# A change to a kernel

A Trainium2 kernel in Tile. Each change is traced through the code before it is run; then its result is given, and at the end why.

## The inputs

From the reference program:

~~~python
D_MODEL = 1024
BATCH = 1
SEQ = 2048
DEPTH = 1
GRID_W = 64
CTX_LEN = 256
D_MIX = D_MODEL
D_ATTN = D_MIX // 2
D_POOL = D_MIX - D_ATTN
MLA_HEADS = 4
QK_NOPE_DIM = 128
QK_ROPE_DIM = 64
QK_HEAD_DIM = QK_NOPE_DIM + QK_ROPE_DIM
V_HEAD_DIM = D_ATTN // MLA_HEADS
Q_LORA_RANK = 256
KV_LORA_RANK = 128
ROPE_AXIS_DIM = QK_ROPE_DIM // 2
ROPE_BASE = 10000.0
POOL_WINDOWS = (2, 4, 8, 16)
POOL_GROUPS = len(POOL_WINDOWS)
POOL_GROUP_DIM = D_POOL // POOL_GROUPS
Q_BLOCK = 128
NORM_EPS = 1e-6
OFF_CQ = 0
OFF_CKV = OFF_CQ + Q_LORA_RANK
OFF_KR = OFF_CKV + KV_LORA_RANK
OFF_GA = OFF_KR + QK_ROPE_DIM
OFF_PIN = OFF_GA + D_ATTN
OFF_GP = OFF_PIN + D_POOL
D_IN_PROJ = OFF_GP + D_POOL
kernel_name = "hymba_mla_pool_adaln_prefix"
_drawn_inputs = setup_inputs
def setup_inputs(seed: int = 0) -> dict:
    key = jax.random.key(seed)
    ks = jax.random.split(key, 20)
    f32 = jnp.float32
    nrm = lambda k, shape, s: jax.random.normal(k, shape, f32) * s
    return {
        "x": nrm(ks[0], (BATCH, SEQ, D_MODEL), 1.0),
        "c": nrm(ks[1], (BATCH, D_MODEL), 1.0),
        "ctx": nrm(ks[2], (BATCH, CTX_LEN, D_MODEL), 1.0),
        "c_ctx": nrm(ks[3], (D_MODEL,), 1.0),
        "w_mod": nrm(ks[4], (DEPTH, D_MODEL, 3 * D_MODEL), 0.5 * D_MODEL ** -0.5),
        "b_mod": nrm(ks[5], (DEPTH, 3 * D_MODEL), 0.02),
        "norm_g": 1.0 + nrm(ks[6], (DEPTH, D_MODEL), 0.1),
        "w_in": nrm(ks[7], (DEPTH, D_MODEL, D_IN_PROJ), D_MODEL ** -0.5),
        "q_lora_g": 1.0 + nrm(ks[8], (DEPTH, Q_LORA_RANK), 0.1),
        "w_uq": nrm(ks[9], (DEPTH, Q_LORA_RANK, MLA_HEADS * QK_HEAD_DIM), Q_LORA_RANK ** -0.5),
        "kv_lora_g": 1.0 + nrm(ks[10], (DEPTH, KV_LORA_RANK), 0.1),
        "w_ukv": nrm(ks[11], (DEPTH, KV_LORA_RANK, MLA_HEADS * (QK_NOPE_DIM + V_HEAD_DIM)), KV_LORA_RANK ** -0.5),
        "q_norm_g": 1.0 + nrm(ks[12], (DEPTH, QK_HEAD_DIM), 0.1),
        "k_norm_g": 1.0 + nrm(ks[13], (DEPTH, QK_HEAD_DIM), 0.1),
        "w_pool": nrm(ks[14], (DEPTH, POOL_GROUPS, POOL_GROUP_DIM, POOL_GROUP_DIM), POOL_GROUP_DIM ** -0.5),
        "pool_scale": 1.0 + nrm(ks[15], (DEPTH, D_POOL), 0.1),
        "w_out": nrm(ks[16], (DEPTH, D_MIX, D_MODEL), D_MIX ** -0.5),
    }
def setup_inputs(seed=0):
    import zlib
    import numpy as np
    out = dict(_drawn_inputs(seed))
    spreads = {}
    factors = {'ctx': 8.0,
     'c_ctx': 8.0,
     'b_mod': 5.518,
     'norm_g': 2.944,
     'q_lora_g': 8.0,
     'w_uq': 4.885,
     'kv_lora_g': 8.0,
     'q_norm_g': 8.0,
     'k_norm_g': 8.0,
     'pool_scale': 4.402}
    for name, (base, spread) in spreads.items():
        noise = np.random.default_rng([zlib.crc32(name.encode()), seed]).standard_normal(out[name].shape)
        drawn = base * np.exp(spread * noise) if base else spread * noise
        out[name] = __import__('jax').numpy.asarray(drawn.astype(out[name].dtype))
    for name, factor in factors.items():
        out[name] = (out[name] * factor).astype(out[name].dtype)
    return out
~~~

## The kernel

This version passes the check below.

~~~python
from contextlib import ExitStack
import concourse.bass as bass
import concourse.tile as tile
from concourse import mybir
from concourse.masks import make_identity
from concourse._compat import with_exitstack
F32 = mybir.dt.float32
F32R = mybir.dt.float32r
AF = mybir.ActivationFunctionType
ALU = mybir.AluOpType
AX = mybir.AxisListType
S, L, D = 2048, 256, 1024
KT = D // 128
H = 4
DN, DR, DV = 128, 64, 128
DQK = DN + DR
QR = 256
NTOK = 448
HB = 256
NKEY = L + S
NJ = NKEY // 128
EPS = 1e-6
SCALE = DQK ** -0.5
KW, VW = 768, 1152
CHUNKS = ((0, 512), (512, 512), (1024, 512), (1536, 512), (2048, 256))
G_A, G_PIN, G_P = 448, 960, 1472
@with_exitstack
def tile_hybrid_block(ctx: ExitStack, tc: tile.TileContext, x, c, cx, c_ctx, w_mod, b_mod, norm_g,
                      w_in, q_lora_g, w_uq, kv_lora_g, w_ukv, q_norm_g, k_norm_g, w_pool,
                      pool_scale, w_out, rope_t, edge_t, out):
    nc = tc.nc
    x, cx, out = x[0], cx[0], out[0]
    w_mod, w_in, w_uq, w_ukv, w_pool, w_out = (w[0] for w in (w_mod, w_in, w_uq, w_ukv, w_pool, w_out))
    b_mod, norm_g, q_lora_g, kv_lora_g = b_mod[0], norm_g[0], q_lora_g[0], kv_lora_g[0]
    q_norm_g, k_norm_g, pool_scale, c = q_norm_g[0], k_norm_g[0], pool_scale[0], c[0]
    cst = ctx.enter_context(tc.tile_pool(name="cst", bufs=1))
    sb = ctx.enter_context(tc.tile_pool(name="sb", bufs=1))
    sm = ctx.enter_context(tc.tile_pool(name="sm", bufs=3))
    ps = ctx.enter_context(tc.tile_pool(name="ps", bufs=1, space=bass.MemoryType.PSUM))
    dr = ctx.enter_context(tc.tile_pool(name="dr", bufs=1, space=bass.MemoryType.DRAM))
    BUFS = {"W": 5, "B": 8, "M": 6, "T": 10, "U": 5}
    PBUFS = {"A": 5, "X": 2, "O": 1}
    uid = [0]
    def nm(s):
        uid[0] += 1
        return f"{s}{uid[0]}"
    def st(tag, shape, dt=F32):
        return sb.tile([128] + list(shape), dt, tag=tag, bufs=BUFS[tag], name=nm(tag))
    def pt(tag, cols=512):
        return ps.tile([128, cols], F32, tag=tag, bufs=PBUFS[tag], name=nm("p" + tag))
    def small(n, tag):
        return sm.tile([128, n], F32, tag=tag, name=nm(tag))
    def split(src, hi, lo):
        nc.scalar.activation(out=hi, in_=src, func=AF.Copy)
        nc.vector.tensor_tensor(out=lo, in0=src, in1=hi.bitcast(F32), op=ALU.subtract)
    def rsqrt_mean(ssq, n, k, tag):
        t = small(k, tag + "m")
        nc.vector.tensor_scalar(out=t, in0=ssq, scalar1=1.0 / n, scalar2=EPS, op0=ALU.mult, op1=ALU.add)
        r = small(k, tag + "r")
        nc.gpsimd.tensor_tensor(out=r, in0=t, in1=nhalf[:, :k], op=ALU.pow)
        return r
    kd = dr.tile([H, 3, 128, 3, KW], F32, name="kd")
    vd = dr.tile([H, 2, 128, 2, VW], F32, name="vd")
    qd = dr.tile([H, 128, S], F32, name="qd")
    qrd = dr.tile([2, 128, S], F32, name="qrd")
    gad = dr.tile([H, 128, S], F32, name="gad")
    brd = dr.tile([2, H, 128, S], F32, name="brd")
    gated = dr.tile([D], F32, name="gated")
    rvd = dr.tile([16, 512], F32, name="rvd")
    ident = cst.tile([128, 128], F32, name="ident")
    make_identity(nc, ident)
    nhalf = cst.tile([128, 8], F32, name="nhalf")
    nc.vector.memset(nhalf, -0.5)
    junk = cst.tile([128, D], mybir.dt.bfloat16, name="junk")
    ones = cst.tile([128, 1], F32, name="ones")
    nc.vector.memset(ones, 1.0)
    def to_cols(vecs, name):
        rows = st("T", [128])
        n = 0
        for v in vecs:
            k = v.shape[0] // 128
            nc.sync.dma_start(out=rows[n:n + k, :], in_=v.rearrange("(a b) -> a b", b=128))
            n += k
        p = pt("X")
        nc.tensor.transpose(p[:, :n], rows[0:n, :], ident[0:n, 0:n])
        col = cst.tile([128, n], F32, name=name)
        nc.vector.tensor_copy(out=col, in_=p[:, :n])
        return col
    ccol = to_cols((c, c_ctx), "ccol")
    sc = cst.tile([128, 16], F32, name="sc")
    nc.scalar.activation(out=sc, in_=ccol, func=AF.Silu)
    half_src = {"c": (cx, 0)}
    for i in range(8):
        half_src[i] = (x, i * HB)
    xt = {}
    def load_x(hf):
        src, t0 = half_src[hf]
        t = st("B", [2, D])
        xt[hf] = t
        for k in range(2):
            nc.sync.dma_start(out=t[:, k], in_=src[t0 + k * 128:t0 + (k + 1) * 128, :])
            ssq = small(1, "xs")
            nc.scalar.activation(out=junk, in_=t[:, k], func=AF.Square, accum_out=ssq)
            r = rsqrt_mean(ssq, D, 1, "x")
            nc.vector.tensor_scalar(out=t[:, k], in0=t[:, k], scalar1=r, scalar2=None, op0=ALU.mult)
    scv = sc.rearrange("p (s k) -> p k s", k=KT)
    mcols = []
    for part in (1, 0):
        mp = [pt("A") for _ in range(2)]
        for k2 in range(KT // 2):
            wr = st("B", [2, D])
            nc.sync.dma_start(out=wr, in_=w_mod[k2 * 256:(k2 + 1) * 256, part * D:(part + 1) * D].rearrange("(k p) n -> p k n", p=128))
            for kk in range(2):
                k = 2 * k2 + kk
                for n in range(2):
                    nc.tensor.matmul(mp[n][0:2, :], lhsT=scv[:, k, :], rhs=wr[:, kk, n * 512:(n + 1) * 512],
                                     start=(k == 0), stop=(k == KT - 1))
        if part:
            load_x(0)
        mrow = st("M", [D])
        nc.scalar.copy(out=mrow[0:2, 0:512], in_=mp[0][0:2, :])
        nc.vector.tensor_copy(out=mrow[0:2, 512:1024], in_=mp[1][0:2, :])
        mc = pt("X")
        mcv = mc[:, 0:16].rearrange("p (k s) -> p k s", s=2)
        for k in range(KT):
            nc.tensor.transpose(mcv[:, k, :], mrow[0:2, k * 128:(k + 1) * 128], ident[0:2, 0:2])
        if part:
            col = to_cols((norm_g, b_mod, q_lora_g, kv_lora_g, q_norm_g[0:128], k_norm_g[0:128], pool_scale), "col")
            normc, bmc = col[:, 0:8], col[:, 8:32]
            qlc, kvlc, psc = col[:, 32:34], col[:, 34:35], col[:, 37:41]
        modc = cst.tile([128, KT, 2], F32, name=f"modc{part}")
        nc.vector.tensor_tensor(out=modc, in0=mcv, in1=bmc[:, part * 8:part * 8 + 8].unsqueeze(2).broadcast_to([128, KT, 2]),
                                op=ALU.add)
        mcols.append(modc)
    ac, shc = cst.tile([128, KT, 2], F32, name="ac"), mcols[1]
    nc.vector.scalar_tensor_tensor(out=ac, in0=mcols[0], scalar=1.0, in1=normc.unsqueeze(2).broadcast_to([128, KT, 2]),
                                   op0=ALU.add, op1=ALU.mult)
    FORDER = [(f, g) for g in range(H) for f in (G_PIN, G_P, G_A)]
    wq = []
    def load_w(n):
        f, g = FORDER[n % 12]
        raw = st("M", [KT, 128])
        nc.sync.dma_start(out=raw, in_=w_in[:, f + g * 128:f + (g + 1) * 128].rearrange("(k p) n -> p k n", p=128))
        w = st("B", [2, KT, 128], F32R)
        split(raw, w[:, 0], w[:, 1])
        wq.append(w)
    load_w(0)
    load_x(1)
    wth = [st("B", [2304], F32R) for _ in range(2)]
    wtl = st("W", [4608], F32R)
    wtok = [[w[:, 0:1792].rearrange("p (k n) -> p k n", k=4) for w in wth],
            [wtl[:, i * 1792:(i + 1) * 1792].rearrange("p (k n) -> p k n", k=4) for i in range(2)]]
    ukv = [[w[:, 1792:2304] for w in wth], [wtl[:, 3584 + i * 512:4096 + i * 512] for i in range(2)]]
    for kk in range(4):
        raw = st("M", [2, NTOK])
        nc.sync.dma_start(out=raw, in_=w_in[kk * 256:(kk + 1) * 256, 0:NTOK].rearrange("(k p) n -> p k n", p=128))
        k0 = kk % 2 * 2
        split(raw, wtok[0][kk // 2][:, k0:k0 + 2, :], wtok[1][kk // 2][:, k0:k0 + 2, :])
    uw_ = st("W", [4608], F32R)
    uq = [uw_[:, i * 1536:(i + 1) * 1536].rearrange("p (k n) -> p k n", k=2) for i in range(2)]
    wp_ = st("M", [2, H, 128], F32R)
    wph, wpl = wp_[:, 0], wp_[:, 1]
    raw = st("M", [H, 128])
    nc.sync.dma_start(out=raw, in_=w_pool.rearrange("g c d -> c g d"))
    split(raw, wph, wpl)
    raw = st("M", [H * 256])
    nc.sync.dma_start(out=raw, in_=w_ukv)
    nc.vector.tensor_scalar(out=raw, in0=raw, scalar1=kvlc, scalar2=None, op0=ALU.mult)
    for i in range(2):
        split(raw[:, i * 512:(i + 1) * 512], ukv[0][i], ukv[1][i])
    for k in range(2):
        raw = st("M", [H * DQK])
        nc.sync.dma_start(out=raw, in_=w_uq[k * 128:(k + 1) * 128, :])
        nc.vector.tensor_scalar(out=raw, in0=raw, scalar1=qlc[:, k:k + 1], scalar2=None, op0=ALU.mult)
        split(raw, uq[0][:, k, :], uq[1][:, k, :])
    gqk = cst.tile([128, 1], F32, name="gqk")
    nc.vector.tensor_tensor(out=gqk, in0=col[:, 35:36], in1=col[:, 36:37], op=ALU.mult)
    edge = cst.tile([128, 4, 16], F32, name="edge")
    nc.sync.dma_start(out=edge, in_=edge_t.partition_broadcast(128))
    gr = cst.tile([128, 2, 2, DR], F32, name="gr")
    for i, g in ((0, q_norm_g), (1, k_norm_g)):
        nc.sync.dma_start(out=gr[:, i, 0], in_=g[DN:].partition_broadcast(128))
        a, b = (gr[:, i, j].rearrange("p (a b c) -> p a b c", a=2, b=2) for j in range(2))
        for j in range(2):
            nc.vector.tensor_copy(out=b[:, :, j], in_=a[:, :, 1 - j])
    kg = gr[:, 1, 0]
    hT = {}
    def prod(hf):
        if hf not in xt:
            load_x(hf)
        t = xt.pop(hf)
        si = 1 if hf == "c" else 0
        hw = st("W", [2, KT, HB], F32R)
        hi, lo = hw[:, 0], hw[:, 1]
        hT[hf] = (hi, lo)
        for k2 in range(KT // 2):
            p = pt("X")
            pv = p.rearrange("p (k n) -> p k n", k=2)
            for kk in range(2):
                for k in range(2):
                    kt = k2 * 2 + kk
                    nc.tensor.transpose(pv[:, kk, k * 128:(k + 1) * 128], t[:, k, kt * 128:(kt + 1) * 128], ident)
            h = st("T", [2, HB])
            for kk in range(2):
                kt = k2 * 2 + kk
                nc.vector.tensor_scalar(out=h[:, kk, :], in0=pv[:, kk, :], scalar1=ac[:, kt, si:si + 1],
                                        scalar2=shc[:, kt, si:si + 1], op0=ALU.mult, op1=ALU.add)
            split(h, hi[:, k2 * 2:k2 * 2 + 2, :], lo[:, k2 * 2:k2 * 2 + 2, :])
            yield
    def tok(hf, k):
        hi, lo = hT[hf]
        is_c = hf == "c"
        c0 = QR if is_c else 0
        if not is_c:
            cs = st("U", [2, DR])
            nc.sync.dma_start(out=cs, in_=rope_t[hf * 2 + k])
            tab = st("U", [4, DR])
            nc.gpsimd.tensor_tensor(out=tab.rearrange("p (a b) d -> p a b d", a=2), in0=gr,
                                    in1=cs.unsqueeze(1).broadcast_to([128, 2, 2, DR]), op=ALU.mult)
        if True:
            j = k if is_c else 2 + hf * 2 + k
            t0 = 0 if is_c else hf * HB + k * 128
            ksl = slice(k * 128, (k + 1) * 128)
            p = pt("A")
            n = 0
            for kt in range(KT):
                wh, wl = (w[kt // 4][:, kt % 4, c0:NTOK] for w in wtok)
                for a, b in ((hi, wh), (hi, wl), (lo, wh)):
                    nc.tensor.matmul(p[:, c0:NTOK], lhsT=a[:, kt, ksl], rhs=b, start=(n == 0), stop=(n == 23))
                    n += 1
            u = st("T", [NTOK])
            nc.scalar.copy(out=u[:, c0:NTOK], in_=p[:, c0:NTOK])
            ssq = small(3, "us")
            for i, (a, b) in enumerate(((0, 256), (256, 384), (384, 448))):
                if i or not is_c:
                    nc.scalar.activation(out=junk[:, a:b], in_=u[:, a:b], func=AF.Square, accum_out=ssq[:, i:i + 1])
            rkv = rsqrt_mean(ssq[:, 1:2], 128, 1, "kv")
            nc.vector.tensor_scalar(out=u[:, 256:384], in0=u[:, 256:384], scalar1=rkv, scalar2=None, op0=ALU.mult)
            kr = sm.tile([128, DR], F32, tag="krp", bufs=2, name=nm("kr"))
            if is_c:
                nc.gpsimd.tensor_tensor(out=kr, in0=u[:, 384:448], in1=kg, op=ALU.mult)
            else:
                rq = rsqrt_mean(ssq[:, 0:1], QR, 1, "cq")
                nc.vector.tensor_scalar(out=u[:, 0:256], in0=u[:, 0:256], scalar1=rq, scalar2=None, op0=ALU.mult)
                kr2 = sm.tile([128, DR], F32, tag="krq", bufs=2, name=nm("kr2"))
                nc.gpsimd.tensor_tensor(out=kr, in0=u[:, 384:448], in1=tab[:, 2, :], op=ALU.mult)
                uv = u[:, 384:448].rearrange("p (a b c) -> p a b c", a=2, b=2)
                sv = tab[:, 3, :].rearrange("p (a b c) -> p a b c", a=2, b=2)
                kv2 = kr2.rearrange("p (a b c) -> p a b c", a=2, b=2)
                for b in range(2):
                    nc.gpsimd.tensor_tensor(out=kv2[:, :, b, :], in0=uv[:, :, 1 - b, :], in1=sv[:, :, b, :], op=ALU.mult)
                nc.gpsimd.tensor_tensor(out=kr, in0=kr, in1=kr2, op=ALU.add)
            yield
            first = 2 if is_c else 0
            tp = pt("X")
            for i in range(first, 3):
                nc.tensor.transpose(tp[:, i * 128:(i + 1) * 128], u[:, i * 128:(i + 1) * 128], ident)
            lh, ll = st("T", [3, 128], F32R), st("T", [3, 128], F32R)
            tv = tp[:, 0:384].rearrange("p (i n) -> p i n", i=3)
            split(tv[:, first:], lh[:, first:], ll[:, first:])
            yield
            kvp = [pt("A") for _ in range(2)]
            for b in range(2):
                for n, (a, w) in enumerate(((lh, 0), (lh, 1), (ll, 0))):
                    nc.tensor.matmul(kvp[b], lhsT=a[:, 2, :], rhs=ukv[w][b],
                                     start=(n == 0), stop=(n == 2))
            sk = small(H, "sk")
            vh, vl = st("T", [H, 128], F32R), st("T", [H, 128], F32R)
            kn = st("T", [H, 128])
            krs = st("U", [H, DR])
            for b in range(2):
                v4 = kvp[b].rearrange("p (h n) -> p h n", h=2)
                for i in range(2):
                    nc.scalar.activation(out=junk[:, 0:128], in_=v4[:, i, 0:128], func=AF.Square,
                                         accum_out=sk[:, 2 * b + i:2 * b + i + 1])
                split(v4[:, :, 128:256], vh[:, 2 * b:2 * b + 2, :], vl[:, 2 * b:2 * b + 2, :])
            nc.vector.tensor_scalar(out=sk, in0=sk, scalar1=ssq[:, 2:3], scalar2=None, op0=ALU.add)
            rk = rsqrt_mean(sk, DQK, H, "k")
            for b in range(2):
                v4 = kvp[b].rearrange("p (h n) -> p h n", h=2)
                nc.vector.tensor_tensor(out=kn[:, 2 * b:2 * b + 2, :], in0=v4[:, :, 0:128],
                                        in1=rk[:, 2 * b:2 * b + 2].unsqueeze(2).broadcast_to([128, 2, 128]),
                                        op=ALU.mult)
            nc.vector.tensor_tensor(out=krs, in0=kr.unsqueeze(1).broadcast_to([128, H, DR]),
                                    in1=rk.unsqueeze(2).broadcast_to([128, H, DR]), op=ALU.mult)
            kt_, ksl2 = j // 6, slice((j % 6) * 128, (j % 6 + 1) * 128)
            vt_, vsl = j // 9, slice((j % 9) * 128, (j % 9 + 1) * 128)
            nc.sync.dma_start(out=vd[:, vt_, :, 0, vsl].rearrange("h p n -> p h n"), in_=vh.bitcast(F32))
            nc.sync.dma_start(out=vd[:, vt_, :, 1, vsl].rearrange("h p n -> p h n"), in_=vl.bitcast(F32))
            if not is_c:
                qs = st("M", [H, DQK])
                qsf = qs.rearrange("p h n -> p (h n)")
                sqq = small(H, "sq")
                for b in range(2):
                    qp = pt("A")
                    n = 0
                    for i in range(2):
                        for a, w in ((lh, 0), (lh, 1), (ll, 0)):
                            nc.tensor.matmul(qp[:, 0:384], lhsT=a[:, i, :], rhs=uq[w][:, i, b * 384:(b + 1) * 384],
                                             start=(n == 0), stop=(n == 5))
                            n += 1
                    nc.scalar.copy(out=qsf[:, b * 384:(b + 1) * 384], in_=qp[:, 0:384])
                for h in range(H):
                    nc.scalar.activation(out=junk[:, 0:DQK], in_=qs[:, h, :], func=AF.Square, accum_out=sqq[:, h:h + 1])
                rq = rsqrt_mean(sqq, DQK, H, "q")
                nc.vector.tensor_tensor(out=qs, in0=qs, in1=rq.unsqueeze(2).broadcast_to([128, H, DQK]), op=ALU.mult)
                m1 = st("U", [H, DR])
                m2 = st("U", [H, DR])
                nc.gpsimd.tensor_tensor(out=m1, in0=qs[:, :, DN:], in1=tab[:, 0:1, :].broadcast_to([128, H, DR]),
                                        op=ALU.mult)
                for a in range(2):
                    for b in range(2):
                        o = a * 32 + b * 16
                        s = DN + a * 32 + (1 - b) * 16
                        nc.gpsimd.tensor_tensor(out=m2[:, :, o:o + 16], in0=qs[:, :, s:s + 16],
                                                in1=tab[:, 1:2, o:o + 16].broadcast_to([128, H, 16]), op=ALU.mult)
                nc.gpsimd.tensor_tensor(out=m1, in0=m1, in1=m2, op=ALU.add)
            yield
            tp = pt("X")
            for h in range(H):
                nc.tensor.transpose(tp[:, h * 128:(h + 1) * 128], kn[:, h, :], ident)
            kh, kl = st("T", [H, 128], F32R), st("T", [H, 128], F32R)
            khf, tpf = kh.rearrange("p h n -> p (h n)"), kl.rearrange("p h n -> p (h n)")
            nc.scalar.activation(out=khf, in_=tp, func=AF.Identity, scale=gqk)
            nc.vector.scalar_tensor_tensor(out=tpf, in0=tp, scalar=gqk, in1=khf.bitcast(F32),
                                           op0=ALU.mult, op1=ALU.subtract)
            nc.sync.dma_start(out=kd[:, kt_, :, 0, ksl2].rearrange("h p n -> p h n"), in_=kh.bitcast(F32))
            nc.sync.dma_start(out=kd[:, kt_, :, 1, ksl2].rearrange("h p n -> p h n"), in_=kl.bitcast(F32))
            tp = pt("X")
            for i in range(2):
                nc.tensor.transpose(tp[:, i * 128:(i + 1) * 128],
                                    krs[:, 2 * i:2 * i + 2, :].rearrange("p h n -> p (h n)"), ident)
            rh, rl = st("U", [2, 128], F32R), st("U", [2, 128], F32R)
            split(tp[:, 0:256].rearrange("p (i n) -> p i n", i=2), rh, rl)
            for b in range(2):
                for r, t in ((0, rh), (64, rl)):
                    nc.sync.dma_start(out=kd[b::2, kt_, r:r + 64, 2, ksl2].rearrange("h p n -> p h n"),
                                      in_=t[b * 64:(b + 1) * 64].bitcast(F32))
            if is_c:
                return
            tp = pt("X")
            for h in range(H):
                nc.tensor.transpose(tp[:, h * 128:(h + 1) * 128], qs[:, h, 0:DN], ident)
            qo = st("T", [H, 128])
            nc.scalar.copy(out=qo.rearrange("p h n -> p (h n)"), in_=tp)
            nc.sync.dma_start(out=qd[:, :, t0:t0 + 128].rearrange("h p n -> p h n"), in_=qo)
            tp = pt("X")
            for i in range(2):
                nc.tensor.transpose(tp[:, i * 128:(i + 1) * 128],
                                    m1[:, 2 * i:2 * i + 2, :].rearrange("p h n -> p (h n)"), ident)
            qro = st("U", [2, 128])
            nc.vector.tensor_copy(out=qro, in_=tp[:, 0:256].rearrange("p (i n) -> p i n", i=2))
            nc.sync.dma_start(out=qrd[:, :, t0:t0 + 128].rearrange("h p n -> p h n"), in_=qro)
    pinc = cst.tile([128, H, 16], F32, name="pinc")
    nc.vector.memset(pinc, 0.0)
    gpc = cst.tile([128, H, 8], F32, name="gpc")
    nc.vector.memset(gpc, 0.0)
    def feat_mm(n, halves, got):
        if n + 1 < 48:
            load_w(n + 1)
        w = wq.pop(0)
        p = pt("A")
        for i, hf in enumerate(halves):
            hi, lo = hT[hf]
            m = 0
            for kt in range(KT):
                for a, b in ((0, hi), (0, lo), (1, hi)):
                    nc.tensor.matmul(p[:, i * HB:(i + 1) * HB], lhsT=w[:, a, kt, :], rhs=b[:, kt, :],
                                     start=(m == 0), stop=(m == 23))
                    m += 1
            if i == 0:
                yield
        got.append(p)
    def feat(b):
        halves = (2 * b, 2 * b + 1)
        t0 = b * 512
        last = t0 + 512 == S
        o0 = max(t0 - 8, 0)
        o1 = S if last else t0 + 504
        a, e = o0 - t0 + 16, o1 - t0 + 16
        for g in range(H):
            got = []
            pin = st("T", [536])
            nc.gpsimd.tensor_copy(out=pin[:, 0:16], in_=pinc[:, g, :])
            yield from feat_mm(b * 12 + g * 3, halves, got)
            nc.scalar.copy(out=pin[:, 16:528], in_=got.pop())
            if last:
                nc.gpsimd.memset(pin[:, 528:536], 0.0)
            else:
                nc.gpsimd.tensor_copy(out=pinc[:, g, :], in_=pin[:, 512:528])
            rng = {g + 1: (a, e)}
            for m in range(g + 1, 1, -1):
                hh = 2 ** (m - 2)
                rng[m - 1] = (rng[m][0] - hh, rng[m][1] + hh)
            cur = pin
            for m in range(1, g + 2):
                lo_, hi_ = rng[m]
                nxt = st("T", [536])
                dl, dh = (1, 0) if m == 1 else (2 ** (m - 2), 2 ** (m - 2))
                nc.vector.tensor_tensor(out=nxt[:, lo_:hi_], in0=cur[:, lo_ - dl:hi_ - dl],
                                        in1=cur[:, lo_ + dh:hi_ + dh], op=ALU.add)
                cur = nxt
            if b == 0:
                nc.vector.tensor_tensor(out=cur[:, 16:24], in0=cur[:, 16:24], in1=edge[:, g, 0:8], op=ALU.mult)
            if last:
                nc.vector.tensor_tensor(out=cur[:, 520:528], in0=cur[:, 520:528], in1=edge[:, g, 8:16], op=ALU.mult)
            nc.vector.scalar_tensor_tensor(out=cur[:, a:e], in0=cur[:, a:e], scalar=1.0 / 2 ** (g + 1),
                                           in1=pin[:, a:e], op0=ALU.mult, op1=ALU.subtract)
            ph, pl = st("T", [536], F32R), st("T", [536], F32R)
            split(cur[:, a:e], ph[:, a:e], pl[:, a:e])
            yield
            gp = st("T", [520])
            nc.gpsimd.tensor_copy(out=gp[:, 0:8], in_=gpc[:, g, :])
            yield from feat_mm(b * 12 + g * 3 + 1, halves, got)
            nc.scalar.activation(out=gp[:, 8:520], in_=got.pop(), func=AF.Silu)
            if not last:
                nc.gpsimd.tensor_copy(out=gpc[:, g, :], in_=gp[:, 512:520])
            yield
            yield from feat_mm(b * 12 + g * 3 + 2, halves, got)
            ga = st("T", [512])
            nc.scalar.activation(out=ga, in_=got.pop(), func=AF.Silu)
            nc.sync.dma_start(out=gad[g, :, t0:t0 + 512], in_=ga)
            n0 = a
            while n0 < e:
                n1 = e if e - n0 <= 512 else n0 + 260
                pp = pt("O")
                for n, (w, r) in enumerate(((wph, ph), (wph, pl), (wpl, ph))):
                    nc.tensor.matmul(pp[:, 0:n1 - n0], lhsT=w[:, g, :], rhs=r[:, n0:n1],
                                     start=(n == 0), stop=(n == 2))
                bo = st("T", [512])
                nc.vector.scalar_tensor_tensor(out=bo[:, 0:n1 - n0], in0=pp[:, 0:n1 - n0], scalar=psc[:, g:g + 1],
                                               in1=gp[:, n0 - 8:n1 - 8], op0=ALU.mult, op1=ALU.mult)
                nc.sync.dma_start(out=brd[1, g, :, t0 + n0 - 16:t0 + n1 - 16], in_=bo[:, 0:n1 - n0])
                n0 = n1
            yield
    def gate_row():
        acc = st("M", [D])
        for k in range(KT):
            yield
            wr = st("M", [D])
            nc.sync.dma_start(out=wr, in_=w_mod[k * 128:(k + 1) * 128, 2 * D:3 * D])
            if k == 0:
                nc.vector.tensor_scalar(out=acc, in0=wr, scalar1=sc[:, 0:1], scalar2=None, op0=ALU.mult)
            else:
                nc.vector.scalar_tensor_tensor(out=acc, in0=wr, scalar=sc[:, k:k + 1], in1=acc,
                                               op0=ALU.mult, op1=ALU.add)
        yield
        g = st("M", [D])
        bm = st("M", [D])
        nc.sync.dma_start(out=bm[0:1, :], in_=b_mod[2 * D:3 * D].unsqueeze(0))
        for n in range(2):
            p = pt("X")
            nc.tensor.matmul(p[0:1, :], lhsT=ones, rhs=acc[:, n * 512:(n + 1) * 512], start=True, stop=True)
            nc.vector.tensor_tensor(out=g[0:1, n * 512:(n + 1) * 512], in0=p[0:1, :],
                                    in1=bm[0:1, n * 512:(n + 1) * 512], op=ALU.add)
        nc.sync.dma_start(out=gated.unsqueeze(0), in_=g[0:1, :])
    def run(*gens):
        for g in gens:
            for _ in g:
                pass
    def side(items):
        for it in items:
            if callable(it):
                it()
                yield
            else:
                yield from it()
    AT = (0, 1, 3, 5)
    KV_AT, ATT_AT, ATT_N = 76, 88, 3
    TOK_AT = dict(zip([(hf, k) for hf in (0, 1, "c", 2, 3, 4, 5, 6, 7) for k in range(2)],
                      (0, 4, 8, 12, 16, 20, 25, 30, 35, 40, 49, 54, 59, 64, 72, 75, 78, 81)))
    PROD_AT = {"c": (4, 2), 2: (20, 1), 4: (40, 2), 6: (64, 2)}
    GATE_AT = (30, 2)
    plan = {}
    for key, s0 in TOK_AT.items():
        g = tok(*key)
        for d in AT:
            plan.setdefault(s0 + d, []).insert(0, g)
    for hf, (s0, d) in PROD_AT.items():
        g = prod(hf)
        for i in range(4):
            plan.setdefault(s0 + d * i, []).append(g)
    g = gate_row()
    for i in range(10):
        plan.setdefault(GATE_AT[0] + GATE_AT[1] * i, []).append(g)
    K, V, qop = {}, {}, {}
    def load_k(h, tiles):
        for i in tiles:
            t = st("B", [3, KW], F32R)
            nc.sync.dma_start(out=t.bitcast(F32), in_=kd[h, i])
            K.setdefault(h, []).append(t)
    def load_v(h, tiles=(0, 1)):
        for i in tiles:
            t = st("B", [2, VW], F32R)
            nc.sync.dma_start(out=t.bitcast(F32), in_=vd[h, i])
            V.setdefault(h, []).append(t)
    qraw = {}
    def load_q(blk):
        h, qb = blk
        qn, qr = st("T", [512]), st("T", [512])
        rsl = slice(qb * 32, (qb + 1) * 32)
        nc.sync.dma_start(out=qn.rearrange("p (n r) -> p n r", n=16),
                          in_=qd[h].rearrange("p (n r) -> p n r", n=16)[:, :, rsl])
        r0 = (h % 2) * 64
        for i in range(2):
            nc.sync.dma_start(out=qr[i * 64:(i + 1) * 64, :].rearrange("p (n r) -> p n r", n=16),
                              in_=qrd[h // 2, r0:r0 + 64].rearrange("p (n r) -> p n r", n=16)[:, :, rsl])
        qraw[blk] = (qn, qr)
    def split_q(blk):
        h, qb = blk
        qn, qr = qraw.pop(blk)
        t = qslot[(h * 4 + qb) % 2]
        for a, raw in ((0, qn), (2, qr)):
            v = raw.rearrange("p (s n i r) -> p s i n r", s=2, n=4, i=2)
            tv = t.rearrange("p a (s i n r) -> p a s i n r", s=2, n=4, i=2)
            for s in range(2):
                split(v[:, s], tv[:, a, s], tv[:, a + 1, s])
        qop[blk] = t
    qslot, tbuf, pbuf = [], [], []
    blocks = [(h, qb) for h in range(H) for qb in range(4)]
    TP, RS = {}, {}
    def ksegs(c0, w):
        segs = []
        while w:
            i, o = divmod(c0, KW)
            n = min(w, KW - o)
            segs.append((i, o, n))
            c0, w = c0 + n, w - n
        return segs
    def scores(p, i):
        blk = blocks[p // 2]
        kt, q = K[blk[0]], qop[blk]
        q0 = (p % 2) * 256 + i * 128
        qs = slice(q0, q0 + 128)
        if i == 0:
            if p < 2:
                tbuf.append(st("W", [4, 2, NJ, 32]))
            TP[p] = tbuf[p % 2]
        mx = small(8, "mx")
        sp = []
        for n, (c0, w) in enumerate(CHUNKS):
            b = pt("A" if n < 4 else "X")
            s0 = 0
            for ki, o, sn in ksegs(c0, w):
                for m, (a, c) in enumerate(((0, 0), (0, 1), (1, 0), (2, 2), (3, 2))):
                    nc.tensor.matmul(b[:, s0:s0 + sn], lhsT=q[:, a, qs], rhs=kt[ki][:, c, o:o + sn],
                                     start=(m == 0), stop=(m == 4))
                s0 += sn
            nc.vector.reduce_max(mx[:, n:n + 1], b[:, :w], axis=AX.X)
            sp.append(b)
            if n < 4:
                yield
        ng = small(1, "nm")
        nc.vector.reduce_max(ng, mx[:, 0:5], axis=AX.X)
        nc.vector.tensor_scalar(out=ng, in0=ng, scalar1=-SCALE, scalar2=None, op0=ALU.mult)
        rs = small(5, f"rs{p % 2}{i}")
        for n, (c0, w) in enumerate(CHUNKS):
            e = st("T", [512])
            nc.scalar.activation(out=e[:, :w], in_=sp[n][:, :w], func=AF.Exp, bias=ng, scale=SCALE,
                                 accum_out=rs[:, n:n + 1])
            j0, j1 = c0 // 128, (c0 + w) // 128
            nc.vector.transpose(TP[p][:, :, i, j0:j1, :].rearrange("p q j b -> p j q b"),
                                e[:, :w].rearrange("p (j q b) -> p j q b", q=4, b=32))
        RS.setdefault(p // 2, []).append(rs)
        yield
    PT = {}
    def shuffle(p):
        src = TP.pop(p)
        if p < 2:
            pbuf.append(st("W", [4, 2, NJ, 32]))
        dst = pbuf[p % 2]
        for iq in range(4):
            for jq in range(4):
                nc.sync.dma_start(out=dst[32 * jq:32 * jq + 32, iq], in_=src[32 * iq:32 * iq + 32, jq])
        PT[p] = dst
    O = {}
    def pv(p):
        blk = blocks[p // 2]
        if p % 2 == 0:
            O[p // 2] = pt("O")
        o = O[p // 2][:, (p % 2) * 256:(p % 2) * 256 + 256]
        src = PT.pop(p).rearrange("p q i j b -> p (q i) j b")
        ts = []
        def halves(j2):
            t = st("M", [2, 2, 8, 32], F32R)
            s2 = src[:, :, 2 * j2:2 * j2 + 2, :].rearrange("p x j b -> p j x b")
            nc.scalar.activation(out=t[:, 0], in_=s2, func=AF.Copy)
            eng = nc.vector if j2 == 4 else nc.gpsimd
            eng.tensor_tensor(out=t[:, 1], in0=s2, in1=t[:, 0].bitcast(F32), op=ALU.subtract)
            ts.append(t)
        for j2 in range(NJ // 2):
            if j2 == 0:
                halves(0)
                halves(1)
            if j2 + 2 < NJ // 2:
                halves(j2 + 2)
            t = ts.pop(0)
            for jj in range(2):
                j = 2 * j2 + jj
                v = V[blk[0]][j // 9]
                vsl = slice((j % 9) * 128, (j % 9 + 1) * 128)
                for m, (a, c) in enumerate(((0, 0), (1, 0), (0, 1))):
                    nc.tensor.matmul(o, lhsT=v[:, a, vsl], rhs=t[:, c, jj], start=(j == 0 and m == 0),
                                     stop=(j == NJ - 1 and m == 2))
            yield
    def norm(n):
        h, qb = blocks[n]
        s4 = small(4, "s4")
        for i in range(4):
            nc.vector.reduce_sum(s4[:, i:i + 1], RS[n][i], axis=AX.X)
        nc.vector.reciprocal(out=s4, in_=s4)
        b = pt("X")
        nc.tensor.transpose(b[0:4, 0:128], s4, ident)
        rr = sm.tile([4, 128], F32, tag="rr", bufs=2, name=nm("rr"))
        nc.vector.tensor_copy(out=rr, in_=b[0:4, 0:128])
        nc.sync.dma_start(out=rvd[n].rearrange("(s n i r) -> s i n r", s=2, n=4, i=2)[0],
                          in_=rr[0:2].rearrange("i (n r) -> i n r", n=4))
        nc.sync.dma_start(out=rvd[n].rearrange("(s n i r) -> s i n r", s=2, n=4, i=2)[1],
                          in_=rr[2:4].rearrange("i (n r) -> i n r", n=4))
        rb = st("T", [512])
        nc.sync.dma_start(out=rb, in_=rvd[n].partition_broadcast(128))
        ga = st("T", [512])
        nc.sync.dma_start(out=ga, in_=gad[h, :, qb * 512:(qb + 1) * 512])
        nc.gpsimd.tensor_tensor(out=ga.rearrange("p (r n) -> p r n", n=16),
                                in0=ga.rearrange("p (r n) -> p r n", n=16),
                                in1=rb.rearrange("p (n r) -> p r n", n=16), op=ALU.mult)
        return ga
    def finish(n, gau):
        h, qb = blocks[n]
        br = st("T", [512])
        nc.vector.tensor_tensor(out=br.rearrange("p (r n) -> p r n", n=16),
                                in0=O.pop(n).rearrange("p (n r) -> p r n", n=16),
                                in1=gau.rearrange("p (r n) -> p r n", n=16), op=ALU.mult)
        nc.sync.dma_start(out=brd[0, h, :, qb * 512:(qb + 1) * 512], in_=br)
    wo = []
    def out_weights():
        for k2 in range(4):
            raw = st("B", [2, D])
            nc.sync.dma_start(out=raw, in_=w_out[k2 * 256:(k2 + 1) * 256, :].rearrange("(k p) n -> p k n", p=128))
            w = st("W", [2, 2, D], F32R)
            split(raw, w[:, 0], w[:, 1])
            wo.append(w)
    NP = 2 * len(blocks)
    def pv_all():
        for p in range(NP):
            if p % 2:
                gau = norm(p // 2)
            yield from pv(p)
            if p % 2:
                finish(p // 2, gau)
    LAG, PER = 22, 10
    pg = pv_all()
    def attn():
        done = 0
        for p in range(NP):
            if p % 2 == 0 and p // 2 + 1 < len(blocks):
                load_q(blocks[p // 2 + 1])
            gc = p * PER
            h = p // 8 + 1
            if h < H and p % 8 in (4, 5, 6):
                load_k(h, (p % 8 - 4,))
            for i in range(2):
                for _ in scores(p, i):
                    gc += 1
                    if gc % 20 == 15 and p // 2 + 1 < len(blocks):
                        split_q(blocks[p // 2 + 1])
                    while done < (gc - LAG) * 9 / PER:
                        next(pg)
                        done += 1
                    yield
            shuffle(p)
            if h < H and p % 8 == 7:
                load_v(h)
    run(prod(0), prod(1))
    load_x("c")
    load_x(2)
    at = attn()
    step = 0
    for b in range(4):
        if b:
            run(prod(2 * b + 1))
            if b < 3:
                load_x(2 * b + 2)
        for _ in feat(b):
            for g in plan.pop(step, ()):
                next(g, None)
            if step == KV_AT:
                load_k(0, (0, 1))
                load_v(0, (0,))
            if step == ATT_AT:
                load_k(0, (2,))
                load_q(blocks[0])
                load_v(0, (1,))
                qw = st("W", [2, 4, 512], F32R)
                qslot.extend(qw[:, i] for i in range(2))
                split_q(blocks[0])
            if step >= ATT_AT:
                for _ in range(ATT_N):
                    next(at)
            step += 1
    for _ in at:
        pass
    out_weights()
    for _ in pg:
        pass
    gb = st("M", [D])
    nc.sync.dma_start(out=gb, in_=gated.partition_broadcast(128))
    for t2 in range(8):
        t0 = t2 * HB
        br = st("B", [8, HB])
        nc.sync.dma_start(out=br, in_=brd[:, :, :, t0:t0 + HB].rearrange("a h p n -> p (a h) n"))
        bh, bl = st("B", [8, HB], F32R), st("B", [8, HB], F32R)
        split(br, bh, bl)
        for k in range(2):
            xr = st("M", [D])
            nc.sync.dma_start(out=xr, in_=x[t0 + k * 128:t0 + (k + 1) * 128, :])
            ksl = slice(k * 128, (k + 1) * 128)
            for n in range(2):
                nsl = slice(n * 512, (n + 1) * 512)
                b = pt("A")
                m = 0
                for kt in range(8):
                    w = wo[kt // 2]
                    for a, c in ((bh, 0), (bh, 1), (bl, 0)):
                        nc.tensor.matmul(b, lhsT=a[:, kt, ksl], rhs=w[:, c, kt % 2, nsl], start=(m == 0), stop=(m == 23))
                        m += 1
                o = st("T", [512])
                nc.vector.tensor_tensor(out=o, in0=b, in1=gb[:, nsl], op=ALU.mult)
                nc.gpsimd.tensor_tensor(out=xr[:, nsl], in0=o, in1=xr[:, nsl], op=ALU.add)
            nc.sync.dma_start(out=out[t0 + k * 128:t0 + (k + 1) * 128, :], in_=xr)
_INS = ['x', 'c', 'ctx', 'c_ctx', 'w_mod', 'b_mod', 'norm_g', 'w_in', 'q_lora_g', 'w_uq', 'kv_lora_g',
        'w_ukv', 'q_norm_g', 'k_norm_g', 'w_pool', 'pool_scale', 'w_out']
_TABS = ('rope_t', 'edge_t')
def _shape_tables():
    import numpy as np
    row = np.repeat(np.arange(S // 64, dtype=np.float32), 64)
    colp = np.tile(np.arange(64, dtype=np.float32), S // 64)
    inv = np.float32(10000.0) ** (-np.arange(16, dtype=np.float32) / np.float32(16))
    ar, ak = row[:, None] * inv, colp[:, None] * inv
    ang = np.concatenate([ar, ar, ak, ak], axis=-1).astype(np.float32)
    cos, sin = np.cos(ang).astype(np.float32), np.sin(ang).astype(np.float32)
    sin[:, 0:16] *= -1
    sin[:, 32:48] *= -1
    rope = np.stack([cos, sin], axis=1).reshape(16, 128, 2, DR)
    edge = np.ones((4, 16), np.float32)
    t = np.concatenate([np.arange(8), np.arange(S - 8, S)])
    for g in range(4):
        w = 2 ** (g + 1)
        cnt = np.clip(t - w // 2 + w, 0, S) - np.clip(t - w // 2, 0, S)
        edge[g] = (np.float32(w) / cnt.astype(np.float32)).astype(np.float32)
    return [np.ascontiguousarray(a) for a in (rope, edge.reshape(64))]
def kernel(**inputs):
    import numpy as _np
    import concourse.bacc as _bacc
    import concourse.tile as _tile
    from concourse import mybir as _mybir
    from concourse.bass_utils import run_bass_kernel_spmd as _run
    nc = _bacc.Bacc("TRN2", target_bir_lowering=False, num_devices=1, dynamic_dma_scratch_size=1024)
    arrays, args = {}, []
    vals = [(n, _np.ascontiguousarray(inputs[n])) for n in _INS]
    vals += list(zip(_TABS, _shape_tables()))
    for name, a in vals:
        arrays[f"in_{name}_dram"] = a
        args.append(nc.dram_tensor(f"in_{name}_dram", a.shape, _mybir.dt.from_np(a.dtype), kind="ExternalInput").ap())
    args.append(nc.dram_tensor("out_0_dram", (1, S, D), F32, kind="ExternalOutput").ap())
    with _tile.TileContext(nc, schedule_with_timeline_sim=True) as tc:
        tile_hybrid_block(tc, *args)
    r = _run(nc, [arrays], core_ids=[0])
    return r.results[0]["out_0_dram"]
~~~

## The check

Each version is built for the chip and then run in the instruction-level simulator with its race detector on. The run must end, and the outputs must be finite and agree with the reference within bounds. A version can fail by a data race, a semaphore race, a deadlock, NaN or inf, wrong values, a read of memory that it has not written, or a refusal by the build. The simulator fills memory that was never written with NaN and refuses most reads of bytes that still belong to an earlier tile. Tile gives a tile its slot at its first write; tiles of one tag take their slots in the order in which the code first writes them, while other ready work may be reordered; a deadlock over slots is found when the kernel is built. The race detector takes semaphore waits and drains, with what follows from them, as order. Queue order serves between TensorE's matmuls and transposes, except in the row-tile case below; on another engine it does not order a compute instruction's write after an earlier compute instruction's read, whatever the distance. It also counts as data races, when nothing orders them, two engines on one PSUM bank and 32-partition quadrant, reads included; two matmuls from different row tiles of one tiling mode into one bank and quadrant; and two Pool instructions in which different Q7 cores both read or both write the same 16 partitions, the cores being counted from each operand's start partition. A wait on an engine's compute instruction covers its earlier compute instructions. Most reads of SBUF or PSUM bytes last written under another tensor's name are refused, padding included.

## Change 1, to the kernel above

~~~diff
--- before.py
+++ after.py
@@ -466,10 +466,10 @@
             else:
                 yield from it()
     AT = (0, 1, 3, 5)
-    KV_AT, ATT_AT, ATT_N = 76, 88, 3
+    KV_AT, Q_AT, ATT_AT, ATT_N = 76, 81, 84, 2
     TOK_AT = dict(zip([(hf, k) for hf in (0, 1, "c", 2, 3, 4, 5, 6, 7) for k in range(2)],
-                      (0, 4, 8, 12, 16, 20, 25, 30, 35, 40, 49, 54, 59, 64, 72, 75, 78, 81)))
-    PROD_AT = {"c": (4, 2), 2: (20, 1), 4: (40, 2), 6: (64, 2)}
+                      (0, 4, 8, 12, 16, 20, 25, 30, 35, 40, 48, 52, 56, 60, 64, 68, 72, 75)))
+    PROD_AT = {"c": (4, 2), 2: (20, 1), 4: (40, 2), 6: (60, 2)}
     GATE_AT = (30, 2)
     plan = {}
     for key, s0 in TOK_AT.items():
@@ -687,7 +687,7 @@
             if step == KV_AT:
                 load_k(0, (0, 1))
                 load_v(0, (0,))
-            if step == ATT_AT:
+            if step == Q_AT:
                 load_k(0, (2,))
                 load_q(blocks[0])
                 load_v(0, (1,))
@@ -695,7 +695,7 @@
                 qslot.extend(qw[:, i] for i in range(2))
                 split_q(blocks[0])
             if step >= ATT_AT:
-                for _ in range(ATT_N):
+                for _ in range(min(ATT_N, 10 - (step - ATT_AT) * ATT_N)):
                     next(at)
             step += 1
     for _ in at:
~~~

### Trace

1. Diff, hunk by hunk.
 - Constants: `KV_AT` stays 76, `Q_AT` = 81 is new, `ATT_AT` goes 88 to 84, `ATT_N` goes 3 to 2.
 - `TOK_AT`: the last eight starts become 48, 52, 56, 60, 64, 68, 72, 75. This moves tags T, U and M, PSUM A and X, and the `kd`, `vd`, `qd`, `qrd` writes.
 - `PROD_AT[6]`: (64, 2) becomes (60, 2). This moves tag W tile `hw` of half 6.
 - `if step == Q_AT`: the loads of K tile 2, V tile 1 and Q (tags B, T, W) move to step 81.
 - The attention loop uses `range(min(ATT_N, 10 - (step - ATT_AT) * ATT_N))`.

2. Step count. Each `g` of `feat` yields three times inside `feat_mm` and three times outside, so 6 per group, 24 per `b`, 96 in all. `b=2` covers steps 48 to 71 and `b=3` covers 72 to 95. All scheduled steps fall inside this range.

3. Attention loop. Steps 84 to 88 give 2 trips each, 10 in all. Step 89 gives min(2, 0) = 0, and step 90 gives `range(-2)`, which is empty. Ten yields are exactly both `i` of `scores(0, ·)`, so `shuffle(0)` is left for the drain loop. `gc` reaches 10, below `LAG` = 22, so `pg` is not advanced. The count closes cleanly.

4. Do the step-81 loads read DRAM that is already written? The last producer, `tok(7, 1)`, starts at 75 and runs at 75, 76, 78, 80. `vd` is written at 78; `kd`, `qd` and `qrd` at 80. `load_q(blocks[0])` and `load_k(0, (2,))` come at 81, after all of them. At 76, `load_k(0, (0, 1))` needs j up to 11, that is halves up to 4, finished by 57; `load_v(0, (0,))` needs j up to 8. These close.

5. Slots. At 81 tag B holds K0, K1, V0, K2, V1 plus two `load_w` tiles, 7 of 8; `wth` has its last use at 78. For tag W, `qw` can take a slot freed by half 5 after step 71, and `tbuf` can take that of `wtl` or `uw_`, last used at 78. In PSUM A, `scores` holds four banks over yields and `feat_mm` one, 5 of 5. No cycle appears.

6. Now `prod(6)` against `tok(6, 0)`. `prod` yields once per `k2`, and each trip writes only `hi[:, k2 * 2:k2 * 2 + 2, :]` and the same part of `lo`. With (60, 2) the trips are:
 - step 60: kt 0, 1
 - step 62: kt 2, 3
 - step 64: kt 4, 5
 - step 66: kt 6, 7

 In `TOK_AT` the keys run in order 0, 1, "c", 2, 3, 4, 5, 6, 7 with two entries each. Index 14 is (6, 0), and its new start is 64.

7. Does the first stage of `tok` need all eight kt? Before its first `yield` it runs `for kt in range(KT)` with `lhsT=a[:, kt, ksl]` over `(hi, wh), (hi, wl), (lo, wh)`, 24 matmuls over kt 0 to 7. So at step 64 it reads kt 4 to 7 of half 6.

8. Which comes first within step 64? Tok generators enter by `.insert(0, g)` and prod generators by `.append(g)`, so `plan[64]` is [tok(6,0), prod(6)]. When the matmuls are traced, only kt 0 to 3 exist. Even the reverse order would leave kt 6 and 7 unwritten until 66. `hT[6]` exists since step 60, so Python raises no KeyError.

9. Can the scheduler mend it? The dependencies follow the traced order: the matmul reads precede the writes of steps 64 and 66, which become write-after-read. Nothing makes the reads wait for later writes. The `hw` tile took its slot at the step-60 write, in a W slot recycled from an earlier half; the bytes of kt 4 to 7 still belong to that earlier tile.

10. Comparison with the other halves. `prod(4)` ends at 46 and `tok(4, 0)` starts at 48. Half "c" ends at 10 and its tok starts at 16. Half 7 is produced whole by `run(prod(7))` before 72, where `tok(7, 0)` starts. `tok(6, 1)` at 68 follows 66. Only (6, 0) is early; the old schedule ended production at 70 and started at 72.

11. Weighing. The early read is certain on every schedule. Before it, no build refusal or slot cycle was found. The forecast is that the matmuls of `tok(6, 0)` at kt = 4 are refused for reading bytes of an earlier tile.

Verdict before the run: it reads memory that it has not written, or goes out of bounds (chance of passing: 3 in 100).

### Result

The version read memory that it had not written, or went out of bounds.

~~~text
RuntimeError: Attempt to read data for sbuf tensor W855_4620 (id: 677) accessed memory that's potentially conflicting with
  - W387_2079 (line 48, id: 317)
~~~

## Trying a fix

Steps 6 to 8 found it: `W855_4620` is likely half 6's `hw`, and `W387_2079` the earlier tile whose bytes its unwritten kt parts still hold. The repair can finish `prod(6)` before step 64; stride 1 does so and keeps both new starts.

~~~diff
--- before.py
+++ after.py
@@ -470,5 +470,5 @@
     TOK_AT = dict(zip([(hf, k) for hf in (0, 1, "c", 2, 3, 4, 5, 6, 7) for k in range(2)],
                       (0, 4, 8, 12, 16, 20, 25, 30, 35, 40, 48, 52, 56, 60, 64, 68, 72, 75)))
-    PROD_AT = {"c": (4, 2), 2: (20, 1), 4: (40, 2), 6: (60, 2)}
+    PROD_AT = {"c": (4, 2), 2: (20, 1), 4: (40, 2), 6: (60, 1)}
     GATE_AT = (30, 2)
     plan = {}
~~~

The four trips fall at 60 to 63, so all eight kt are written before `tok(6, 0)` reads them at 64. Tag W is asked for at the same step as before. The trips at 61 and 63 now meet stages of half 5, but their X and T tiles are released within the trip. A remaining risk is the early `load_q(blocks[1])`, which holds two T tiles from 84 into the drain; the count leaves room. Chance of passing: 88 in 100.

The patched version passed the check.

The pass confirms that production complete by step 63 cures the fault; the version was not run on a chip. It also shows no second fault behind the first, so the early `load_q(blocks[1])` did no harm in the check. No order is added beyond the need. Given up is only the stride of 2 in `prod(6)`, whose trips now fall on consecutive steps. By arithmetic, `6: (57, 2)` would also end at 63; it was not run.

## Why change 1 failed

Tile orders conflicting accesses as the code traces them. A write traced after a read becomes write-after-read and can never supply that read. Nothing in `plan` ties `tok` to `prod`: before the change only the chosen start steps and strides protected the first full read of `hw`.

By the code a chip would be harmed too: the matmuls would multiply stale bytes into the q, k and v of those 128 tokens.

The trace in hindsight. The forecast before the first run was right. Steps 6 to 8 decided it, and step 9 gave the slot mechanism that the message shows, two tensors of tag W.

The first result bears out step 5's finding of no slot cycle, since the simulator ran. It left open the attention loop count of step 3 and the DRAM order of step 4, which lie later than the refused read. The patched version keeps those lines and passes, which agrees with both. The message prints a tensor name and no half, but step 9's "an earlier half" follows from the code: the only other W tiles made before step 60, `wtl` and `uw_`, are read until step 78.

To carry over. When start steps in an interleaving schedule are moved, list every step of each producer's trips and check that each part is written before the consumer's first read of that part, including the order of generators within one step.
